# A change to a kernel

A Trainium2 kernel in raw Bass. Each change is traced through the code before it is run; then its result is given, and at the end why.

## The inputs

From the reference program:

~~~python
D_MODEL = 1024
BATCH = 1
SEQ = 1024
DEPTH = 2
DEC_BATCH = 8
DEC_SEQ = 1
PAST_LEN = 4096
PAGE_SIZE = 128
N_META = 16
N_A_LAYERS = DEPTH // 2
N_B_LAYERS = DEPTH - N_A_LAYERS
HG_HEADS = 8
HG_KDIM = 128
HG_VDIM = D_MODEL // HG_HEADS
HG_FDIM = HG_HEADS * HG_KDIM
HG_CHUNK = 64
LB_FLOOR = 1e-30
MLA_HEADS = 8
KV_LORA = 256
Q_LORA = 384
NOPE_DIM = 128
ROPE_DIM = 64
V_DIM = 128
ROPE_THETA = 10000.0
ATTN_SCALE = (NOPE_DIM + ROPE_DIM) ** -0.5
Q_BLOCK = 128
MASK_VALUE = -1e30
D_FF = 4 * D_MODEL
EPS = 1e-6
kernel_name = "yoco_hgrn2_mla_decoder_step"
~~~

The reference program's inputs, by name, type and shape:

~~~text
x_prompt: float32 [1, 1024, 1024]
x_sample: float32 [8, 1, 1024]
state_hgrn: float32 [1, 8, 8, 128, 128]
cache_ckv: float32 [320, 128, 256]
cache_krope: float32 [320, 128, 64]
page_table: int32 [8, 32]
meta_tokens: float32 [16, 1024]
norm_mix: float32 [2, 1024]
norm_mlp: float32 [2, 1024]
norm_final: float32 [1024]
hg_wq: float32 [1, 1024, 1024]
hg_wf: float32 [1, 1024, 1024]
hg_wi: float32 [1, 1024, 1024]
hg_wg: float32 [1, 1024, 1024]
hg_gnorm: float32 [1, 1024]
hg_wo: float32 [1, 1024, 1024]
hg_lower_bounds: float32 [1, 1024]
norm_kv: float32 [1024]
w_dkv: float32 [1024, 256]
kv_norm: float32 [256]
w_kr: float32 [1024, 64]
w_uk: float32 [256, 8, 128]
w_uv: float32 [256, 8, 128]
w_dq: float32 [1, 1024, 384]
q_norm: float32 [1, 384]
w_uq: float32 [1, 384, 8, 192]
w_o: float32 [1, 1024, 1024]
w_up: float32 [2, 1024, 4096]
w_down: float32 [2, 4096, 1024]
~~~

## The kernel

This version passes the check below. Parts that the changes do not touch are left out, as marked.

~~~python
from contextlib import ExitStack
import numpy as np
import concourse.bass as bass
from concourse import mybir
F32 = mybir.dt.float32
F32R = mybir.dt.float32r
I32 = mybir.dt.int32
ALU = mybir.AluOpType
ACT = mybir.ActivationFunctionType
AX = mybir.AxisListType
P = 128
D = 1024
KD = D // P
SEQ, N_META, DEC = 1024, 16, 8
PROMPT = N_META + SEQ
NTOK = PROMPT + DEC
NB = 3
TC = 350
T = NB * TC
NT = -(-NTOK // P)
FULL = PROMPT // P
TAIL = PROMPT - FULL * P
LAST = NTOK - FULL * P
ONE = TAIL + DEC
HEADS = 8
KV, QL, NOPE, ROPE = 256, 384, 128, 64
KC, KQ = KV // P, QL // P
# ... lines 28 to 53 left out
def passing_sem(k, name):
    handle = k.passing.enter_context(k.nc.semaphore(name))
    k.passing_sems.append(handle)
    return handle
def setup(nc, ctx, dram):
    k = Core()
    k.nc, k.dram = nc, dram
    def sb(name, shape, dt=F32):
        return ctx.enter_context(nc.sbuf_tensor(name, shape, dt))
    def sem(name):
        return ctx.enter_context(nc.semaphore(name))
# ... lines 65 to 75 left out
    k.rstd = sb("rstd", [P, T])
    k.ident = sb("ident", [P, P])
    k.ones = sb("ones", [P, P])
    k.eps = sb("eps", [P, 1])
    k.g_mix = sb("g_mix", [P, 2, KD])
    k.g_mlp = sb("g_mlp", [P, 2, KD])
    k.g_kv = sb("g_kv", [P, KD])
    k.g_q = sb("g_q", [P, KQ])
    k.mlp_sems = {}
    k.lasting_sem = sem
    k.passing = ctx.enter_context(ExitStack())
    k.passing_sems = []
    assert k.h_at % 32 == 0 and k.w_raw_at % 32 == 0
    k.G = ctx.enter_context(nc.psum_tensor("G", [P, 2, NB, 512], F32))
    k.M = ctx.enter_context(nc.psum_tensor("M", [P, 2, 512], F32))
# ... lines 91 to 95 left out
    k.g_done = sem("g_done")
    k.g_free = sem("g_free")
# ... lines 98 to 101 left out
    k.sq_ready = sem("sq_ready")
    k.sq_added = sem("sq_added")
    k.root_ready = sem("root_ready")
    k.rstd_ready = sem("rstd_ready")
    k.hi_ready = sem("hi_ready")
    k.x_ready = sem("x_ready")
    k.stored = sem("stored")
    k.uk_in = sem("uk_in")
    k.q_one = sb("q_one", [P, HEADS, ONE])
    k.qr_one = sb("qr_one", [ROPE, HEADS, ONE])
# ... lines 112 to 117 stand in the diff
    k.n_norm = k.n_sq = k.n_x = 0
    k.n_stored = 0
    k.w_held = False
    k.n_scaled = 0
    return k
def wait_apart(k, eng, sem, value):
    eng.wait_ge(sem, value)
    eng.sem_inc(k.passed, 1)
def split_blocks(k, pool, count, widths=(WB, WB), first=0, n0=None):
    nc, n0, per = k.nc, (k.n_w if n0 is None else n0) + first, len(widths)
    assert n0 % 2 == 0 and per % 2 == 0 and count % per == 0
    with pool.Fori(0, count // per) as i:
        for j, width in enumerate(widths):
# ... lines 131 to 136 left out
            nc.gpsimd.tensor_tensor(low, raw, high, ALU.subtract).then_inc(k.w_split, 1)
def split_block(k, pool, n, width):
# ... lines 139 to 144 left out
    nc.gpsimd.tensor_tensor(low, raw, high, ALU.subtract).then_inc(k.w_split, 1)
# ... lines 146 to 150 left out
def split_scaled(k, pool, n, width, gain, count):
# ... lines 152 to 155 left out
    nc.gpsimd.tensor_tensor(rows, rows, gain.unsqueeze(2).broadcast_to([P, KD, width]), ALU.mult).then_inc(k.w_scaled, 1)
# ... lines 157 to 160 left out
    nc.gpsimd.tensor_tensor(low, raw, high, ALU.subtract).then_inc(k.w_split, 1)
def load_block(k, sp, n, slot, nk, width, src):
    sp.wait_ge(k.w_split, n + 1)
    dst = k.w_raw[:, slot, 0:nk * width].rearrange("p (t n) -> p t n", t=nk)
    sp.dma_start(dst, src).then_inc(k.w_loaded[slot], 16)
# ... lines 166 to 184 left out
def norm_act_tile(k, act, t, src, gain, sq, hi, n_sq):
    nc = k.nc
    if t >= 2:
        act.wait_ge(k.sq_added, n_sq + t - 1)
    nc.scalar.activation(sq(t), src(t), ACT.Square).then_inc(k.sq_ready, 1)
    if gain:
        nc.scalar.activation(hi[:, t, :], src(t), ACT.Copy, scale=gain(t)).then_inc(k.hi_ready, 1)
    else:
        nc.scalar.activation(hi[:, t, :], src(t), ACT.Copy).then_inc(k.hi_ready, 1)
def norm_act_root(k, act, width, root, g):
    act.wait_ge(k.g_done, g + 1)
    k.nc.scalar.activation(in3(root), tile(k, g % 2), ACT.Sqrt, bias=k.eps[:, 0:1],
                           scale=1.0 / width).then_inc(k.root_ready, 1)
def norm_act(k, act, src, gain, nk, sq, hi, width, root, g, n_sq, n_x):
    for t in range(nk):
        norm_act_tile(k, act, t, src, gain, lambda t: sq[:, t % 2, :], hi, n_sq)
    norm_act_root(k, act, width, root, g)
def norm_dve_tile(k, dve, t, src, gain, sq, hi, lo, total, n_sq, n_x):
    nc = k.nc
    dve.wait_ge(k.sq_ready, n_sq + t + 1)
    if t == 0:
        nc.vector.tensor_copy(total, sq(t)).then_inc(k.sq_added, 1)
    else:
        dve.wait_ge(k.sq_added, n_sq + t)
        nc.vector.tensor_tensor(total, total, sq(t), ALU.add).then_inc(k.sq_added, 1)
    dve.wait_ge(k.hi_ready, n_x + t + 1)
    if gain:
        nc.vector.scalar_tensor_tensor(out=lo[:, t, :], in0=src(t), scalar=gain(t), in1=hi[:, t, :],
                                       op0=ALU.mult, op1=ALU.subtract).then_inc(k.x_ready, 1)
    else:
        nc.vector.tensor_tensor(lo[:, t, :], src(t), hi[:, t, :], ALU.subtract).then_inc(k.x_ready, 1)
def norm_dve_root(k, dve, root, rstd, n_norm):
    dve.wait_ge(k.root_ready, n_norm + 1)
    dve.sem_inc(k.g_free, 1)
    k.nc.vector.reciprocal(rstd, root).then_inc(k.rstd_ready, 1)
    dve.wait_ge(k.rstd_ready, n_norm + 1)
def norm_dve(k, dve, src, gain, nk, sq, hi, lo, total, root, rstd, g, n_sq, n_x, n_norm):
    for t in range(nk):
        norm_dve_tile(k, dve, t, src, gain, lambda t: sq[:, t % 2, :], hi, lo, total, n_sq, n_x)
    norm_dve_root(k, dve, root, rstd, n_norm)
def norm_pe(k, pe, nk, total, g, n_sq):
    pe.wait_ge(k.sq_added, n_sq + nk)
    if g >= 2:
        pe.wait_ge(k.g_free, g - 1)
    for c in range(NB):
        last = k.nc.tensor.matmul(k.G[:, g % 2, c, 0:TC], k.ones[:, :], total[:, c * TC:(c + 1) * TC],
                                  start=True, stop=True)
    last.then_inc(k.g_done, 1)
def load_tokens(k):
    nc, dr = k.nc, k.dram
    xp = dr["x_prompt"][0]
    head = P - N_META
    with ExitStack() as mem:
        x_in = mem.enter_context(nc.sbuf_tensor("x_in", [P, NT, D], F32))
        table = mem.enter_context(nc.sbuf_tensor("table", [P, DEC], I32))
        quarter = mem.enter_context(nc.sbuf_tensor("quarter", [P, 2, DEC], I32))
        table_in, numbered = passing_sem(k, "table_in"), passing_sem(k, "numbered")
        first, last, consts, ident_in, filled = (passing_sem(k, n) for n in (
# ... lines 243 to 252 stand in the diff
                sp.dma_start(x_in[0:N_META, 0, :], dr["meta_tokens"]).then_inc(first, 16)
                sp.dma_start(x_in[N_META:P, 0, :], xp[0:head, :]).then_inc(first, 16)
                for j, (a, b) in enumerate(pairs):
                    sp.dma_start(x_in[:, a:b, :], xp[head + (a - 1) * P:head + (b - 1) * P, :].rearrange(
# ... lines 257 to 263 stand in the diff
            def _(act):
                act.dma_start(k.ident[:, :], dr["ident"]).then_inc(ident_in, 16)
# ... lines 266 to 284 stand in the diff
                pe.wait_ge(ident_in, 16)
                pe.sem_inc(k.w_used, 2)
                for t in range(NT):
                    if t == 0:
                        pe.wait_ge(first, 32)
                    if t % 2 == 1 and t < FULL:
                        pe.wait_ge(middle[t // 2], 16)
                    if t == FULL:
                        pe.wait_ge(last, 32)
                    if t >= 2:
                        pe.wait_ge(k.g_free, t - 1)
                    n = P if t < FULL else LAST
                    for f in range(KD):
                        ins = pe.transpose(k.G[:, t % 2, f // 4, (f % 4) * P:(f % 4) * P + n],
                                           x_in[0:n, t, f * P:(f + 1) * P], k.ident[0:n, 0:n])
                    ins.then_inc(k.g_done, 1)
                pe.wait_ge(k.g_done, NT)
                pe.sem_inc(k.m_free[0], 1)
                pe.sem_inc(k.m_free[1], 1)
            @block.vector
            def _(dve):
# ... lines 306 to 311 stand in the diff
                dve.wait_ge(numbered, 2 * (P // PAGES) + 1)
# ... lines 313 to 325 stand in the diff
UNIT_NAMES = ("v0 v1 i0 i1 v2 i2 i3 i4 i5 half whole0 whole1 k0 k1 k2 kv0 kv1 kv2 one0 one1 "
              "late o0 o1 o2 sums back0 back1 back2").split()
UNIT_AT = {name: u for u, name in enumerate(UNIT_NAMES)}
assert len(UNIT_NAMES) == M_HEAD
LATE = DEC // 2
SIDE = 32
SIDES = P // SIDE
# ... lines 333 to 350 left out
def hgrn(k, w_out):
    nc, dr = k.nc, k.dram
# ... lines 353 to 355 left out
    w0, g0, m0, sq0, x0, nn0 = k.n_w, k.n_g, k.n_m, k.n_sq, k.n_x, k.n_norm
# ... lines 357 to 369 left out
    with ExitStack() as mem:
        def sb(name, shape, dt=F32):
            return mem.enter_context(nc.sbuf_tensor(name, shape, dt))
# ... lines 373 to 376 left out
        qf = sb("qf", [P, 2, T])
        q_new, f_new = qf[:, 0, :], qf[:, 1, :]
        k_new, v_new, z_new, sig = (sb(n, [P, T]) for n in ("k_new", "v_new", "z_new", "sig"))
        Q, K, o_head = (sb(n, [P, T]) for n in ("Q", "K", "o_head"))
        gates = sb("gates", [P, n_gates])
        v_tok, k_tok = (sb(n, [P, NT, P]) for n in ("v_tok", "k_tok"))
        A = sb("A", [P, NT, P])
        A_side = sb("A_side", [P, FULL, SIDE])
        ident_side = sb("ident_side", [P, SIDE])
        S = sb("S", [P, NT + 1, P])
        s_old, s_new = (sb(n, [P, DEC, P]) for n in ("s_old", "s_new"))
        k_one = sb("k_one", [P, DEC, P])
        f_dec = sb("f_dec", [P, DEC])
        pick = sb("pick", [NB * SIDE, NB, P])
# ... lines 391 to 397 stand in the diff
        x_hi = sb("h_x_hi", [P, KD, T], F32R)
        x_lo_at = nc.sbuf_base
        x_lo = sb("h_x_lo", [P, KD, T], F32R)
        assert x_lo_at % 32 == 0
        o_back = nc.alloc_sbuf_tensor_at("o_back", [P, KD, T], F32, offset=x_lo_at)
        w_out0, g_out0, x_out0 = w0 + 4 * HEADS, g0 + 1 + 4 * HEADS, x0 + KD
        m.place(base, x_lo_at - X_BYTES, base + 2 * X_BYTES, ua_total[:, 0:2, :], k.xg_hi, k.xg_lo,
                g_out0 + KD + n_tiles - 1)
        def sem(n):
# ... lines 407 to 412 stand in the diff
        level = sem("level")
        v_there, k_there = sem("v_tok"), sem("k_tok")
        k_one_there = sem("k_one")
        states = sem("states")
        o_there = sem("o_head")
# ... lines 418 to 429 left out
        with nc.Block() as block:
            @block.sync
            def _(sp):
                def head(i):
                    for slot, w in enumerate((wq, wf, wi, wg)):
                        load_block(k, sp, i * 4 + w0 + slot, slot % 2, KD, P, rows_of(w, KD, i * P, P))
                def store(h):
                    sp.wait_ge(o_ready, h + 1)
                    sp.dma_start(o_scratch[bass.ds(h, 1)].rearrange("o p t -> (o p) t"),
                                 o_head[:, :]).then_inc(o_stored, 16)
# ... lines 440 to 445 stand in the diff
                    store(i - 2)
                def load_early(j):
                    load_block(k, sp, w_out0 + j, j % 2, n_early, P, rows_of(w_out, n_early, EARLY_TILES[j] * P, P))
                def load_last(j, first, count):
                    load_block(k, sp, w_out0 + j, j % 2, 1, count * P,
                               rows_of(w_out, 1, EARLY_TILES[first] * P, count * P, n_early * P))
# ... lines 452 to 455 left out
                sp.wait_ge(k.g_done, g_out0)
# ... lines 457 to 467 left out
                m.sp(sp, lambda t: sp.wait_ge(k.g_free, FINAL_ADD[t] + g_out0))
            @block.gpsimd
            def _(pool):
                for n in range(1, 5):
                    split_block(k, pool, w0 + n, WB)
                for n in range(5, 4 * HEADS):
# ... lines 474 to 479 stand in the diff
                x = act_parts(x_hi, x_lo)
                def gemm_tile(i, j, t):
                    n, g = i * 4 + w0 + j, i * 4 + g0 + 1 + j
                    if t == 0:
                        pe.wait_ge(k.w_split, n + 3)
                        pe.wait_ge(k.g_free, g - 1)
                        free_block(k, pe, g)
                    ins = products(nc, banks(k, (g0 + 1 + j) % 2), w_parts(k, j % 2, P), x, (t,), KD)
                    if t == KD - 1:
                        ins.then_inc(k.g_done, 1)
# ... lines 490 to 493 left out
                def small(h, u, makers):
# ... lines 495 to 499 left out
                def turns(h, u, a, src):
                    small(h, u, [lambda m, c=c: pe.transpose(
                        m[0:P if c < FULL else LAST, (c % 4) * P:(c % 4 + 1) * P],
                        src[:, chunk(c, P if c < FULL else LAST)], k.ident[:, :])
                        for c in range(4 * a, min(4 * a + 4, NT))])
# ... lines 505 to 507 left out
                def inner_scores(h, u, lhs, rhs, tail):
                    makers = [lambda m, c=c, j=j: part(m, j * SIDE, c * SIDE, lhs, c * P + j * SIDE, rhs,
                                                       c * P + j * SIDE, SIDE)
                              for c in range(FULL) for j in range(SIDES)]
                    if tail:
                        makers.append(lambda m: part(m, 0, FULL * SIDE, lhs, FULL * P, rhs, FULL * P, TAIL))
                    small(h, u, makers)
                def half_scores(h, u):
                    small(h, u, [lambda m, c=c, b=b: part(m, (2 * b + c % 2) * SIDE, c // 2 * SIDE, K,
                                                          c * P + b * 64, Q, c * P + b * 64 + SIDE, SIDE)
                                 for c in range(FULL) for b in range(2)])
                def whole_scores(h, u):
                    for a in range(2):
                        small(h, f"{u}{a}", [lambda m, c=c: part(m, c % 2 * 64, c % 4 // 2 * 64, K, c * P, Q, c * P + 64, 64)
                                         for c in range(4 * a, 4 * a + 4)])
                def outputs(m, c, n):
                    out = m[:, (c % 4) * P:(c % 4) * P + n]
                    ins = nc.tensor.matmul(out, v_tok[0:n, c, :], A[0:n, c, 0:n], start=True, stop=(c == 0))
                    if c > 0:
                        ins = nc.tensor.matmul(out, S[:, c, :], Q[:, chunk(c, n)], start=False, stop=True)
# ... lines 528 to 602 left out
                def out_product(g, w, head, start, stop):
# ... lines 604 to 608 left out
                    if stop:
                        last.then_inc(k.g_done, 1)
                def early_step(step):
                    j, a = step // n_early, step % n_early
                    n, g, head = w_out0 + j, g_out0 + j, EARLY_HEADS[a]
                    if a == 0:
                        pe.wait_ge(k.w_split, n + 3)
                        pe.wait_ge(k.g_free, g - 1)
                        free_block(k, pe, g)
                    if j == 0:
                        pe.wait_ge(k.x_ready, x_out0 + a + 1)
                    out_product(g, lambda part: w_parts(k, j % 2, P)(part, head), head, a == 0, a == n_early - 1)
                def begin(n, g):
                    pe.wait_ge(k.w_split, n + 3)
                    pe.wait_ge(k.g_free, g - 1)
                    free_block(k, pe, g)
                def whole(j, g):
                    begin(w_out0 + j, g)
                    for head in (*EARLY_HEADS, HEADS - 1):
                        if head == HEADS - 1:
                            pe.wait_ge(k.x_ready, x_out0 + HEADS)
                        out_product(g, lambda part: w_parts(k, j % 2, P)(part, head), head, head == EARLY_HEADS[0],
                                    head == HEADS - 1)
                def last_head(a):
# ... lines 633 to 635 left out
                    pe.wait_ge(k.g_free, g - 1)
# ... lines 637 to 643 left out
                whole(n_tiles, g_out0 + n_tiles)
                for a in range(n_tiles):
                    last_head(a)
                for a in range(2):
                    whole(n_tiles + 3 + a, g_out0 + 2 * n_tiles + 1 + a)
                free_block(k, pe, g_out0 + KD + n_tiles)
                k.w_held = False
                m.pe(pe)
# ... lines 652 to 659 stand in the diff
                for dst, src in ((lb[:, :, 0], dr["hg_lower_bounds"][0]), (g_head[:, :], dr["hg_gnorm"][0])):
                    act.dma_start(dst, src.rearrange("(t p) -> p t", p=P),
                                  allow_slow_non_contiguous=True).then_inc(consts, 16)
                norm_act_root(k, act, D, root, g0)
                def load_states(h):
                    act.dma_start(s_old[:, :, :], dr["state_hgrn"][0, :, bass.ds(h, 1)].rearrange(
                        "b o k v -> k (b o) v")).then_inc(s_loaded, 16)
                def evac(i, j):
# ... lines 668 to 670 left out
                    elif j == 1:
                        act.wait_ge(lin, i * 3 + 2)
                        nc.scalar.activation(k_new[:, :], f_new, ACT.Sigmoid, scale=-1.0)
# ... lines 674 to 677 left out
                def from_turns(h, u, a, dst):
                    b, n = use(h, u)
                    act.wait_ge(k.m_done, n + 1)
                    if a < 2:
                        nc.scalar.activation(dst[:, 4 * a:4 * a + 4, :],
                                             k.M[:, b, :].rearrange("p (c n) -> p c n", n=P),
                                             ACT.Copy).then_inc(k.m_free[b], 1)
                    else:
                        nc.scalar.activation(dst[0:LAST, FULL, :], k.M[0:LAST, b, 0:P],
                                             ACT.Copy).then_inc(k.m_free[b], 1)
                def out_of(h, u, at, width):
                    b, n = use(h, u)
                    act.wait_ge(k.m_done, n + 1)
                    nc.scalar.activation(o_head[:, at:at + width], k.M[:, b, 0:width], ACT.Copy).then_inc(k.m_free[b], 1)
                def unit_out(h, u):
                    act.wait_ge(k.m_free[UNIT_AT[u] % 2], freed(h, u) + 1)
                def rec(h, slot):
                    if slot == 0:
                        if isinstance(h, int):
                            act.wait_ge(k.g_done, g_out0)
                            high(EARLY_HEADS[0])
                        wait_apart(k, act, gated, h + 1)
                        nc.scalar.activation(f_dec[:, :], f_new[:, PROMPT:NTOK], ACT.Copy).then_inc(f_there, 1)
                        nc.scalar.activation(Q[:, PROMPT:T], q_new[:, PROMPT:T], ACT.Copy).then_inc(f_there, 1)
                        from_turns(h, "v0", 0, v_tok)
                        from_turns(h, "v1", 1, v_tok)
                    elif slot == 2:
# ... lines 705 to 707 left out
                        act.sem_inc(v_there, 1)
# ... lines 709 to 727 left out
                    elif slot == 8:
# ... lines 729 to 732 left out
                        act.sem_inc(k_there, 1)
                    elif slot == 9:
                        from_turns(h, "k2", 2, k_tok)
                        unit_out(h, "k2")
                        act.sem_inc(k_there, 1)
                    elif slot == 12:
                        act.wait_ge(states, h + 1)
                        act.dma_start(dr["state_hgrn_prompt"][0, 0, bass.ds(h, 1)].rearrange(
                            "o k v -> (o k) v"), S[:, NT, :]).then_inc(s_stored, 16)
# ... lines 742 to 745 left out
                        if isinstance(h, int):
                            act.wait_ge(k.x_ready, x_out0 + 1)
# ... lines 748 to 752 left out
                    elif slot == 13:
# ... lines 754 to 756 left out
                        nc.scalar.activation(sig[:, :], o_head[:, :], ACT.Square).then_inc(o_there, 1)
                    elif slot == 14:
                        b, n = use(h, "sums")
                        act.wait_ge(k.m_done, n + 1)
                        nc.scalar.activation(root_rows, k.M[0:NB * SIDE, b, 0:TC], ACT.Sqrt,
                                             bias=k.eps[0:NB * SIDE, 0:1], scale=1.0 / P).then_inc(k.m_free[b], 1)
                        unit_out(h, "sums")
                        act.sem_inc(rooted, 1)
# ... lines 765 to 771 left out
                act.sem_inc(s_stored, 32)
# ... lines 773 to 777 left out
                def high(head):
# ... lines 779 to 783 left out
                    nc.scalar.activation(x_hi[:, head, :], src, ACT.Copy).then_inc(k.hi_ready, 1)
                h = HEADS - 1
                for slot in range(SLOTS):
                    rec(h, slot)
                    if slot == 0:
                        for head in EARLY_HEADS[1:]:
                            high(head)
                    elif slot == 3:
# ... lines 792 to 816 stand in the diff
                link(nc.vector.reciprocal(share, e))
                link(nc.vector.tensor_tensor(share, share, e, ALU.mult))
                link(nc.vector.tensor_tensor(e, share, share, ALU.subtract))
                link(nc.vector.tensor_scalar(rest, e, -1.0, 1.0, ALU.mult, ALU.add))
                link(nc.vector.tensor_scalar(floor, e, LB_FLOOR, None, ALU.max))
                def take(i, j):
                    g = i * 4 + g0 + 1 + j
                    dst = (q_new, f_new, v_new[:, :], z_new[:, :])[j]
                    dve.wait_ge(k.g_done, g + 1)
                    ins = nc.vector.tensor_tensor(in3(dst), tile(k, (g0 + 1 + j) % 2), in3(k.rstd[:, :]),
                                                  ALU.mult)
                    ins.then_inc(k.g_free, 1)
                    dve.wait_ge(k.g_free, g + 1)
                    dve.sem_inc(staged if j == 2 else lin, 1)
                def gate(i, j):
# ... lines 832 to 834 left out
                    elif j == 1:
# ... lines 836 to 839 left out
                        dve.sem_inc(gated, 1)
# ... lines 841 to 853 left out
                def select(h, u, li, tail):
# ... lines 855 to 858 left out
                    if li < 0:
                        mask = ident_side[:, :].unsqueeze(1).broadcast_to([P, FULL, SIDE])
                        link_apart(nc.vector.tensor_tensor(last, last_src, k.ident[0:TAIL, 0:TAIL], ALU.mult))
# ... lines 862 to 874 left out
                def rec(h, slot):
                    if 1 <= slot <= len(LEVELS):
# ... lines 877 to 898 left out
                        dve.sem_inc(level, 1)
                        if li == INNER:
                            spread(h)
                    elif slot in (9, 10):
# ... lines 903 to 909 left out
                        whole, tail_gates = blocks_of(P), blocks_of(TAIL)
                        for c in range(4) if slot == 9 else range(4, NT):
# ... lines 912 to 921 left out
                            if c % 4 == 3 or c == FULL:
                                dve.sem_inc(k.m_free[b], 1)
                    elif slot == 11:
# ... lines 925 to 935 left out
                        dve.sem_inc(states, 1)
# ... lines 937 to 941 left out
                    elif slot == 14:
                        dve.wait_ge(rooted, h + 1)
                        link(nc.vector.reciprocal(root_rows, root_rows))
                        dve.sem_inc(inverted, 1)
                    elif slot == 15:
# ... lines 947 to 953 left out
                        dve.sem_inc(o_ready, 1)
# ... lines 955 to 957 left out
                def prepare_queries():
                    link(nc.vector.tensor_tensor(Q[:, 0:PROMPT], q_new[:, 0:PROMPT], f_new[:, 0:PROMPT], ALU.mult))
                    dve.sem_inc(level, 1)
                def weight_low(h, j):
                    dve.wait_ge(k.w_hi_done, h * 4 + w0 + 4 + j + 1)
                    nc.vector.tensor_tensor(k.w_lo[:, j % 2, :], k.w_raw[:, j % 2, :], k.w_hi[:, j % 2, :],
                                            ALU.subtract).then_inc(k.w_split, 1)
# ... lines 965 to 995 left out
                def low(n):
                    head = EARLY_HEADS[n] if n < n_early else HEADS - 1
                    src = o_head[:, :] if head >= HEADS - 2 else o_back[:, head, :]
                    dve.wait_ge(k.hi_ready, x_out0 + n + 1)
                    nc.vector.tensor_tensor(x_lo[:, head, :], src, x_hi[:, head, :],
                                            ALU.subtract).then_inc(k.x_ready, 1)
# ... lines 1002 to 1024 left out
def free_block(k, pe, g):
    pe.wait_ge(k.g_done, g)
    pe.sem_inc(k.w_used, 1)
def first_product(k, pe, n, g, slot, g_slot, x, x0, nk, width, norm=None, tiles=None):
    if k.w_held:
        pe.sem_inc(k.w_used, 1)
    pe.wait_ge(k.w_split, n + 3)
    pe.wait_ge(k.g_free, g - 1)
    tiles = tiles or tuple(range(nk))
    for i, t in enumerate(tiles):
        if norm and i == nk - 1:
            norm()
        pe.wait_ge(k.x_ready, x0 + i + 1)
        last = products(k.nc, banks(k, g_slot), w_parts(k, slot, width), x, (t,), nk, tiles[0], tiles[-1])
    last.then_inc(k.g_done, 1)
    k.w_held = True
def block_product(k, pe, n, g, slot, g_slot, x, nk, width, at=(0,), m=P, own=False):
    pe.wait_ge(k.w_split, n + 3)
    for j, col in enumerate(at):
        pe.wait_ge(k.g_free, g + j - 1)
# ... lines 1045 to 1048 left out
        last = products(k.nc, outs, w, x, range(1, nk), nk)
        last.then_inc(k.g_done, 1)
    if own:
        free_block(k, pe, g + len(at))
def add_tile(k, dve, g, g_slot, t):
    dve.wait_ge(k.g_done, g + 1)
    h = k.h[:, bass.ds(t, 1), :].rearrange("p o (c n) -> p (o c) n", c=NB)
    k.nc.vector.tensor_tensor(h, h, tile(k, g_slot), ALU.add).then_inc(k.g_free, 1)
# ... lines 1057 to 1075 left out
def in_steps(early, late, middle=(), last=(), first=()):
# ... lines 1077 to 1083 left out
def product_order():
    out = []
    for i in range(PAIRS + 1):
        middle = (("P3", 1), ("P2", 0)) if i == 1 else (("P2", 0), ("P3", 1))
# ... lines 1088 to 1182 left out
class Mlp:
    def __init__(self, k, layer, latent_next=False):
# ... lines 1185 to 1190 left out
        self.up_done, self.early_out, self.taken, self.quarter, self.squared = (
            sem(n) for n in ("up_done", "early_out", "taken", "quarter", "squared"))
# ... lines 1193 to 1211 left out
        self.ua, self.x_hi, self.x_lo = ua, x_hi, x_lo
# ... lines 1213 to 1228 left out
        self.sq = at("sq", [P, 2, HALF], F32, tail_at)
# ... lines 1230 to 1255 left out
        self.total = k.rstd[:, 0:2 * HALF].rearrange("p (c n) -> p c n", c=2)
# ... lines 1257 to 1286 left out
        src = self.up[:, col * P:(col + 1) * P].rearrange("(j two p) n -> p two j n", two=2, p=P)[:, row, :, :]
# ... lines 1288 to 1295 left out
    def store(self, sp, x, p):
        n = QUARTERS[x, p]
        sp.wait_ge(self.squared, self.at("squared", n))
# ... lines 1299 to 1303 left out
    def load_piece(self, sp, n):
        _, g, u = DOWN[n]
        for x, dst in zip(RAW_OF[down_weight(n)], (self.d_raw, self.d_spare)):
# ... lines 1307 to 1309 left out
            sp.dma_start(dst[n % D_SLOTS][:, :, :], src).then_inc(self.piece_in[n % D_SLOTS], 16)
    def load_operand(self, sp, x, g):
# ... lines 1312 to 1316 left out
        src = self.k.kept_a[g * 2 * KH:(g + 1) * 2 * KH, :, c * HALF:(c + 1) * HALF].rearrange(
            "(j two) p n -> p two j n", two=2)[:, row, :, :]
        dst = self.t1_raw if where == "hi" else self.op_raw[name]
# ... lines 1320 to 1372 left out
        last = PAIRS - 1
# ... lines 1374 to 1424 left out
    def act(self, act, final):
        k, nc = self.k, self.k.nc
        copy = ACT.Copy
        def high_scaled(x, j, t, c):
            nc.scalar.activation(self.op_hi[x][:, j, :], self.side(t, c), copy,
                                 scale=self.gain(t)).then_inc(self.x_high, 1)
        def exact(x, j, t, c):
            nc.scalar.activation(self.op_raw[x][:, j, :], self.side(t, c), copy,
                                 scale=self.gain(t)).then_inc(self.x_high, 1)
# ... lines 1434 to 1448 left out
        def early(e, x, p):
# ... lines 1450 to 1452 left out
            dst = self.early[e][:, :].rearrange("p (c n) -> p c n", c=2)
# ... lines 1454 to 1485 left out
        def root(c):
# ... lines 1487 to 1574 left out
        last = PAIRS - 1
# ... lines 1576 to 1603 left out
        def product(x, p, slot, first=False):
# ... lines 1605 to 1673 left out
        last = PAIRS - 1
# ... lines 1675 to 1768 left out
    def norm_add(self, dve, i):
        k, total = self.k, self.k.rstd[:, :]
# ... lines 1771 to 1781 left out
    def dve(self, dve):
# ... lines 1783 to 1785 left out
        def scale(ring, src, c):
# ... lines 1787 to 1927 left out
        last = PAIRS - 1
# ... lines 1929 to 1950 left out
def alloc_keys(k, mem):
    keys = Keys()
    def sb(name, shape, dt=F32):
        return mem.enter_context(k.nc.sbuf_tensor(name, shape, dt))
# ... lines 1955 to 1969 left out
        last = k.nc.tensor.matmul(k.G[0:ROPE, g[1], c, 0:TC], rot, src[:, c * TC:(c + 1) * TC],
                                  start=True, stop=True)
# ... lines 1972 to 1974 left out
def latents(k, keys, m):
    nc, dr = k.nc, k.dram
    w0, g0, m0, sq0, x0, nn0 = k.n_w, k.n_g, k.n_m, k.n_sq - KD, k.n_x - KD, k.n_norm
# ... lines 1978 to 1982 left out
    with ExitStack() as mem:
        def sb(name, shape, dt=F32):
            return mem.enter_context(nc.sbuf_tensor(name, shape, dt))
# ... lines 1986 to 1993 left out
        sq = scratch[:, 0:2 * T].rearrange("p (a n) -> p a n", a=2)
        total = scratch[:, 2 * T:3 * T]
        tok = scratch[:, 0:NT * (KV + ROPE)].rearrange("p (t n) -> p t n", t=NT)
        g_c = sb("g_c", [P, KC])
        csq, csq_added, c_root, c_done, c_hi, kr_lin, roped, kr_hi, consts, tok_there = (
# ... lines 1999 to 2001 left out
        with nc.Block() as block:
# ... lines 2003 to 2025 left out
            def _(act):
# ... lines 2027 to 2032 left out
                act.dma_start(g_c[:, :], dr["kv_norm"].rearrange("(t p) -> p t", p=P),
                              allow_slow_non_contiguous=True).then_inc(consts, 16)
# ... lines 2035 to 2039 left out
                nc.scalar.activation(in3(total[:, :]), tile(k, (g0 + G_CN) % 2), ACT.Sqrt, bias=k.eps[:, 0:1],
                                     scale=1.0 / KV).then_inc(c_root, 1)
# ... lines 2042 to 2187 left out
def prompt_attention(k, keys, scratch):
    nc, dr = k.nc, k.dram
    w0, sq0, x0 = k.n_w, k.n_sq, k.n_x
# ... lines 2191 to 2242 left out
    with ExitStack() as mem:
        def sb(name, shape, dt=F32):
            return mem.enter_context(nc.sbuf_tensor(name, shape, dt))
# ... lines 2246 to 2257 left out
        top, bottom, total, share = (sb("a_" + n, [P, 4]) for n in ("top", "bottom", "total", "share"))
        def sem(n):
            return k.sem("a_" + n)
        consts, rope_half = sem("consts"), sem("rope_half")
# ... lines 2262 to 2285 left out
        with nc.Block() as block:
            @block.sync
            def _(sp):
# ... lines 2289 to 2296 left out
                def load_rope(b, p):
                    sp.wait_ge(k.w_split, w0 + b + 1)
                    dst = k.w_raw[:, b % 2, 0:KQ * P].rearrange("p (t o n) -> p t o n", t=KQ, n=ROPE)
# ... lines 2300 to 2433 left out
            def _(act):
# ... lines 2435 to 2451 left out
                def exps(s):
# ... lines 2453 to 2456 left out
                    nc.scalar.activation(prob[:, s % 2, 0:n_keys], slot(s)[:, 0:n_keys], ACT.Exp,
                                         bias=bottom[:, s % 4:s % 4 + 1], scale=ATTN_SCALE,
                                         accum_out=total[:, s % 4:s % 4 + 1]).then_inc(exp_there, 1)
# ... lines 2460 to 2482 left out
                nc.scalar.activation(root_rows, k.M[0:NB * SIDE, 0, 0:TC], ACT.Sqrt, bias=k.eps[0:NB * SIDE, 0:1],
                                     scale=1.0 / QL).then_inc(rooted, 1)
# ... lines 2485 to 2628 left out
EARLY = SEQ // (SPAN * P)
# ... lines 2630 to 2634 left out
HEAD_ORDER = (2, 3, 4, 5, 6, 7, 0, 1)
# ... lines 2636 to 2640 left out
def sample_attention(k, scratch):
    nc, dr = k.nc, k.dram
    every = DEC * CHUNKS
    steps = EARLY + every
    with ExitStack() as mem:
        def sb(name, shape, dt=F32):
            return mem.enter_context(nc.sbuf_tensor(name, shape, dt))
# ... lines 2648 to 2740 left out
        with nc.Block() as block:
# ... lines 2742 to 2788 left out
            def _(act):
# ... lines 2790 to 2797 left out
                def exps(n):
# ... lines 2799 to 2801 left out
                    nc.scalar.activation(prob[:, :], S, ACT.Exp, bias=bottom[:, n % 2:n % 2 + 1], scale=ATTN_SCALE,
                                         accum_out=stat(sums, tail_sums, n)).then_inc(exped, 1)
# ... lines 2804 to 2818 left out
                nc.scalar.activation(tail_prob, tail_prob, ACT.Exp, bias=tail_stat[:, 0:1], scale=ATTN_SCALE,
                                     accum_out=tail_sums[:, EARLY:EARLY + 1]).then_inc(tail_exped, 1)
# ... lines 2821 to 2848 left out
            def _(pe):
# ... lines 2850 to 2919 left out
                def piece(n, t, thirds):
                    first, last = t == HEAD_ORDER[0], t == HEAD_ORDER[-1]
# ... lines 2922 to 3212 left out
def finish(k):
    nc, dr = k.nc, k.dram
# ... lines 3215 to 3217 left out
    with ExitStack() as mem:
        def sb(name, shape, dt=F32):
            return mem.enter_context(nc.sbuf_tensor(name, shape, dt))
        gain, squares, y = sb("y_gain", [P, D]), sb("y_squares", [P, D]), sb("y", [P, NT, D])
        total, root, inverse = (sb("y_" + n, [P, NT]) for n in ("total", "root", "inverse"))
        stored, y_there, consts, summed, rooted = (k.sem("y_" + n) for n in (
# ... lines 3224 to 3228 left out
        with nc.Block() as block:
# ... lines 3230 to 3242 left out
            def _(act):
                act.dma_start(gain[:, :], dr["norm_final"].unsqueeze(0).broadcast_to([P, D])).then_inc(consts, 16)
                for t in range(NT):
                    n = P if t < FULL else LAST
                    act.wait_ge(k.g_done, g0 + t + 1)
                    nc.scalar.activation(halves(squares[0:n, :]), turned(t), ACT.Square,
                                         accum_out=total[0:n, t:t + 1]).then_inc(summed, 1)
                    act.wait_ge(summed, t + 1)
                    nc.scalar.activation(root[0:n, t:t + 1], total[0:n, t:t + 1], ACT.Sqrt, bias=k.eps[0:n, 0:1],
                                         scale=1.0 / D).then_inc(rooted, 1)
# ... lines 3253 to 3276 left out
def program(nc, dram):
    with ExitStack() as ctx:
# ... lines 3279 to 3282 left out
        with ExitStack() as mem:
# ... lines 3284 to 3287 left out
            mem.enter_context(nc.sbuf_tensor("xg_room", [P, 2 * KD, T], F32R))
# ... lines 3289 to 3332 left out
    for n, shape in OUTPUTS.items():
# ... lines 3334 to 3339 left out
~~~

## The check

Each version is built for the chip and then run in the instruction-level simulator with its race detector on. The run must end, and the outputs must be finite and agree with the reference within bounds. A version can fail by a data race, a semaphore race, a deadlock, NaN or inf, wrong values, a read of memory that it has not written, or a refusal by the build. The simulator fills memory that was never written with NaN and refuses most reads of bytes that still belong to an earlier tile. The race detector takes semaphore waits and drains, with what follows from them, as order. Queue order serves between TensorE's matmuls and transposes, except in the row-tile case below; on another engine it does not order a compute instruction's write after an earlier compute instruction's read, whatever the distance. It also counts as data races, when nothing orders them, two engines on one PSUM bank and 32-partition quadrant, reads included; two matmuls from different row tiles of one tiling mode into one bank and quadrant; and two Pool instructions in which different Q7 cores both read or both write the same 16 partitions, the cores being counted from each operand's start partition. A wait on an engine's compute instruction covers its earlier compute instructions. Most reads of SBUF or PSUM bytes last written under another tensor's name are refused, padding included.

## Change 1, to the kernel above

~~~diff
--- before.py
+++ after.py
@@ -112,6 +112,7 @@
     k.ckv_one = sb("ckv_one", [P, KC, ONE])
     k.kr_one = sb("kr_one", [ROPE, ONE])
     k.page_rows = sb("page_rows", [P, 2, DEC], I32)
+    k.tok_squares = sb("tok_squares", [P, NT])
     k.n_dve = 0
     k.n_w = k.n_g = k.n_m = 0
     k.m_read = [1, 1]
@@ -243,10 +244,7 @@
             "x_first", "x_last", "consts", "ident_in", "filled"))
         pairs = [(t, min(t + 2, FULL)) for t in range(1, FULL, 2)]
         middle = [passing_sem(k, f"x_middle{j}") for j in range(len(pairs))]
-        small = [(k.g_kv, dr["norm_kv"].rearrange("(t p) -> p t", p=P)),
-                 (k.g_q, dr["q_norm"][0].rearrange("(t p) -> p t", p=P))]
-        small += [(k.g_mix[:, j, :], dr["norm_mix"][j].rearrange("(t p) -> p t", p=P)) for j in range(2)]
-        small += [(k.g_mlp[:, j, :], dr["norm_mlp"][j].rearrange("(t p) -> p t", p=P)) for j in range(2)]
+        x_squares = mem.enter_context(nc.sbuf_tensor("x_squares", [P, D], F32))
         with nc.Block() as block:
             @block.sync
             def _(sp):
@@ -257,7 +255,7 @@
                         "(t p) d -> p t d", p=P)).then_inc(middle[j], 16)
                 sp.dma_start(x_in[0:TAIL, FULL, :], xp[SEQ - TAIL:SEQ, :]).then_inc(last, 16)
                 sp.dma_start(x_in[TAIL:LAST, FULL, :], dr["x_sample"][:, 0, :]).then_inc(last, 16)
-                sp.wait_ge(filled, 3)
+                sp.wait_ge(filled, 4)
                 for j, w in enumerate((dr["hg_wq"][0], dr["hg_wf"][0])):
                     load_block(k, sp, j, j, KD, P, rows_of(w, KD, 0, P))
             @block.scalar
@@ -266,19 +264,29 @@
                 for j in range(P // PAGES):
                     act.dma_start(table[j * PAGES:(j + 1) * PAGES, :], dr["page_table"].rearrange("b n -> n b"),
                                   allow_slow_non_contiguous=True).then_inc(table_in, 16)
-                for dst, src in small:
-                    act.dma_start(dst[:, :] if dst.shape != src.shape else dst, src,
-                                  allow_slow_non_contiguous=True).then_inc(consts, 16)
-                act.wait_ge(filled, 3)
-                nc.scalar.activation(k.rstd[:, 0:1], k.eps[:, 0:1], ACT.Square).then_inc(consts, 16)
-                act.wait_ge(consts, 16 * len(small) + 16)
+                act.dma_start(k.g_mix[:, 0, :], dr["norm_mix"][0].rearrange("(t p) -> p t", p=P),
+                              allow_slow_non_contiguous=True).then_inc(consts, 16)
+                act.wait_ge(filled, 4)
+                for t in range(NT):
+                    n = P if t < FULL else LAST
+                    if t == 0:
+                        act.wait_ge(first, 32)
+                    if t % 2 == 1 and t < FULL:
+                        act.wait_ge(middle[t // 2], 16)
+                    if t == FULL:
+                        act.wait_ge(last, 32)
+                    nc.scalar.activation(x_squares[0:n, :], x_in[0:n, t, :], ACT.Square,
+                                         accum_out=k.tok_squares[0:n, t:t + 1]).then_inc(consts, 1)
+                act.wait_ge(consts, 16 + NT)
+                act.sem_inc(k.sq_ready, KD)
             @block.gpsimd
             def _(pool):
                 nc.gpsimd.memset(k.ones[:, :], 1.0).then_inc(k.w_split, 2)
                 nc.gpsimd.memset(k.eps[:, :], EPS).then_inc(filled, 1)
+                nc.gpsimd.memset(k.tok_squares[:, :], 0.0).then_inc(filled, 1)
                 nc.gpsimd.memset(k.w_raw[:, :, :], 0.0).then_inc(filled, 1)
                 nc.gpsimd.memset(k.h[:, :, NTOK:T], 0.0).then_inc(filled, 1)
-                pool.wait_ge(filled, 3)
+                pool.wait_ge(filled, 4)
                 split_block(k, pool, 0, WB)
             @block.tensor
             def _(pe):
@@ -306,6 +314,13 @@
                 for j in range(P // PAGES):
                     for c in range(2):
                         nc.vector.memset(quarter[j * PAGES:(j + 1) * PAGES, c, :], 2 * j + c).then_inc(numbered, 1)
+                for t in range(NT):
+                    n = P if t < FULL else LAST
+                    dve.wait_ge(k.g_done, t + 1)
+                    nc.vector.tensor_copy(
+                        k.h[:, :, t * P:t * P + n],
+                        k.G[:, t % 2, 0:2, :].rearrange("p b (f n) -> p (b f) n", n=P)[:, :, 0:n]
+                    ).then_inc(k.g_free, 1)
                 dve.wait_ge(numbered, 2 * (P // PAGES))
                 dve.wait_ge(table_in, 16 * (P // PAGES))
                 nc.vector.tensor_scalar(table[:, :], table[:, :], 8, None, ALU.mult).then_inc(numbered, 1)
@@ -313,13 +328,6 @@
                 for c in range(2):
                     nc.vector.tensor_tensor(k.page_rows[:, c, :], table[:, :], quarter[:, c, :],
                                             ALU.add).then_inc(numbered, 1)
-                for t in range(NT):
-                    n = P if t < FULL else LAST
-                    dve.wait_ge(k.g_done, t + 1)
-                    nc.vector.tensor_copy(
-                        k.h[:, :, t * P:t * P + n],
-                        k.G[:, t % 2, 0:2, :].rearrange("p b (f n) -> p (b f) n", n=P)[:, :, 0:n]
-                    ).then_inc(k.g_free, 1)
                 dve.wait_ge(numbered, 2 * (P // PAGES) + 3)
         k.n_g += NT
 M_HEAD = 28
@@ -391,7 +399,7 @@
         level_mask = sb("level_mask", [P, INNER, SIDE], I32)
         lb = sb("lb", [P, KD, 5])
         g_head = sb("g_head", [P, KD])
-        total, root, sq = K, Q, qf
+        total, root = K, Q
         root_rows = k_one[0:NB * SIDE, :, :].rearrange("p b n -> p (b n)")[:, 0:TC]
         if nc.sbuf_base < base + 2 * X_BYTES + NB * T * 4:
             sb("h_gap", [P, (base + 2 * X_BYTES + NB * T * 4 - nc.sbuf_base) // 4])
@@ -407,6 +415,9 @@
             return passing_sem(k, "h_" + n)
         back = [sem(f"back{h}") for h in range(n_early - 1)]
         consts = sem("consts")
+        gains = [(k.g_kv[:, :], dr["norm_kv"]), (k.g_q[:, :], dr["q_norm"][0]), (k.g_mix[:, 1, :], dr["norm_mix"][1])]
+        gains += [(k.g_mlp[:, j, :], dr["norm_mlp"][j]) for j in range(2)]
+        all_consts = (SIDES + 2 + len(gains)) * 16
         lin = sem("lin")
         sigd = sem("sig")
         staged = sem("staged")
@@ -440,6 +451,9 @@
                 sp.sem_inc(o_stored, 16)
                 for slot, w in ((2, wi), (3, wg)):
                     load_block(k, sp, w0 + slot, slot % 2, KD, P, rows_of(w, KD, 0, P))
+                for dst, src in gains:
+                    sp.dma_start(dst, src.rearrange("(t p) -> p t", p=P),
+                                 allow_slow_non_contiguous=True).then_inc(consts, 16)
                 head(1)
                 with sp.Fori(2, HEADS) as i:
                     head(i)
@@ -474,6 +488,7 @@
                     cast_block(k, pool, w0 + n, WB)
                 for n, width in enumerate(OUT_WIDTHS):
                     (split_block if n else cast_block)(k, pool, w0 + 4 * HEADS + n, width)
+                pool.wait_ge(consts, all_consts)
                 m.pool(pool)
             @block.tensor
             def _(pe):
@@ -652,8 +667,8 @@
             @block.scalar
             def _(act):
                 for t in range(KD):
-                    norm_act_tile(k, act, t, lambda t: k.h[:, t, :], lambda t: k.g_mix[:, 0, t:t + 1],
-                                  lambda t: sq[:, t % 2, :], x_hi, sq0)
+                    nc.scalar.activation(x_hi[:, t, :], k.h[:, t, :], ACT.Copy,
+                                         scale=k.g_mix[:, 0, t:t + 1]).then_inc(k.hi_ready, 1)
                 for j in range(SIDES):
                     at = slice(j * SIDE, (j + 1) * SIDE)
                     act.dma_start(level_mask[at, :, :], dr["level_mask"][at, 0:INNER, at]).then_inc(consts, 16)
@@ -792,25 +807,35 @@
                         evac(h, 3)
                 high(h)
                 act.wait_ge(s_stored, 32 * HEADS + 32)
+                act.wait_ge(consts, all_consts)
                 m.act(act, lambda t: act.wait_ge(k.g_free, FINAL_ADD[t] + g_out0))
             @block.vector
             def _(dve):
                 link = Chain(dve, k.dve_chain, k.n_dve)
+                whole = total[:, 0:FULL * P].rearrange("p (t n) -> p t n", n=P)
+                nc.vector.tensor_tensor(whole, k.ident[:, :].unsqueeze(1).broadcast_to([P, FULL, P]),
+                                        k.tok_squares[:, 0:FULL].unsqueeze(2).broadcast_to([P, FULL, P]),
+                                        ALU.mult).then_inc(k.sq_added, KD - 1)
+                nc.vector.tensor_tensor(total[:, FULL * P:T], k.ident[:, 0:T - FULL * P],
+                                        k.tok_squares[:, FULL:NT].broadcast_to([P, T - FULL * P]),
+                                        ALU.mult).then_inc(k.sq_added, 1)
+                for t in range(KD):
+                    dve.wait_ge(k.hi_ready, x0 + t + 1)
+                    nc.vector.scalar_tensor_tensor(out=x_lo[:, t, :], in0=k.h[:, t, :], scalar=k.g_mix[:, 0, t:t + 1],
+                                                   in1=x_hi[:, t, :], op0=ALU.mult,
+                                                   op1=ALU.subtract).then_inc(k.x_ready, 1)
                 nc.vector.memset(o_head[:, NTOK:T], 0.0).then_inc(zeroed, 1)
                 nc.vector.memset(A[:, :, :], 0.0).then_inc(zeroed, 1)
                 for j in range(SIDES):
                     at = slice(j * SIDE, (j + 1) * SIDE)
                     nc.vector.tensor_copy(ident_side[at, :], k.ident[at, at]).then_inc(zeroed, 1)
-                for t in range(KD):
-                    norm_dve_tile(k, dve, t, lambda t: k.h[:, t, :], lambda t: k.g_mix[:, 0, t:t + 1],
-                                  lambda t: sq[:, t % 2, :], x_hi, x_lo, total[:, :], sq0, x0)
                 nc.vector.memset(pick[:, :, :], 0.0).then_inc(zeroed, 1)
                 dve.wait_ge(zeroed, 3 + SIDES)
                 for c in range(NB):
                     nc.vector.memset(pick[c * SIDE:(c + 1) * SIDE, c, :], 1.0 / SIDE).then_inc(zeroed, 1)
                 dve.wait_ge(zeroed, 3 + SIDES + NB)
                 norm_dve_root(k, dve, root[:, :], k.rstd[:, :], nn0)
-                dve.wait_ge(consts, (SIDES + 2) * 16)
+                dve.wait_ge(consts, all_consts)
                 raw, e, share, rest, floor = (lb[:, :, j] for j in range(5))
                 link(nc.vector.tensor_tensor(e, raw, raw, ALU.subtract))
                 link(nc.vector.tensor_scalar(e, e, 1.0, None, ALU.add))
~~~

### Trace

1. Hunks in order.
- setup adds `k.tok_squares` [128, 9] F32.
- load_tokens drops the list `small` and adds `x_squares` [128, 1024], one buffer with no slot index.
- SP waits `filled` 4 instead of 3.
- ACT loads only `g_mix[:, 0, :]`, then squares nine token tiles with `accum_out` and raises `sq_ready` by 8.
- Pool gains a memset of `tok_squares`.
- DVE copies G into `k.h` before the page arithmetic.
- In hgrn, `sq` goes, `gains` and `all_consts` appear, and SP issues five gain DMAs.
- Pool, ACT and DVE wait for `all_consts`.
- ACT only makes x_hi. DVE builds a diagonal `total` in K and computes x_lo in its own loop.

2. Constants: NTOK = 1048, T = 1050, NT = 9, FULL = 8, TAIL = 16, LAST = 24, T - FULL*P = 26.

3. `filled`: who raises it? Pool raises it for eps, tok_squares, w_raw and the h tail, which makes 4. The SP, ACT and Pool waits all say 4. Pool's memset of `tok_squares` is therefore complete before ACT's first accumulator write, since ACT executes `act.wait_ge(filled, 4)` first.

4. ACT's inputs in load_tokens. Trip t = 0 waits `first` 32, t = 1 waits `middle[0]`, and t = 2 needs tile 2, which pair (1, 3) in the same `middle[0]` covers. Trip t = 7 waits `middle[3]`, and t = 8 waits `last` 32. These are the same conditions PE uses, and both engines only read x_in. In trip 8 n = 24, which lies within the loaded rows.

5. ACT's outputs in load_tokens: what orders them among themselves? The line is `nc.scalar.activation(x_squares[0:n, :], x_in[0:n, t, :], ACT.Square, accum_out=k.tok_squares[0:n, t:t + 1]).then_inc(consts, 1)`.
- The accumulator columns are disjoint: t = 0 writes column 0, t = 4 column 4, t = 8 column 8.
- The elementwise output is not. Trip 0 writes x_squares partitions 0-127, bytes 0-4095. Trip 1 writes exactly those bytes again, as does every trip to 7, and trip 8 rewrites partitions 0-23.
- Between trips 0 and 1 stands only `middle[0]`, a wait on a DMA that says nothing of ACT's write. Between trips 1 and 2 there is no wait at all. The sole wait on `consts` is `act.wait_ge(consts, 16 + NT)` after the loop.

6. Does ACT's queue order those writes? The check takes waits and drains as order and lets queue order serve between TensorE's matmuls and transposes, except in the row-tile case; ACT is given no such allowance. The Trainium skill's PSUM page calls the ScalarE queue strict FIFO, but issue order alone does not show the check that the earlier write is complete. The printed code shows the contrast. On DVE, `memset(pick[:, :, :], 0.0)` is followed by `dve.wait_ge(zeroed, 3 + SIDES)` before the overlapping pick memsets, a pure write-after-write. In `finish`, `squares` is rewritten only after `act.wait_ge(summed, t + 1)`. Here two writes of the same bytes have no such wait. The values would be harmless, since nobody reads x_squares, but the accesses are unordered.

7. `consts` in load_tokens: one DMA gives 16 and nine activations give 9, total 25, and the wait is 25. Only the full total meets it. The following `sem_inc(k.sq_ready, KD)` supplies the eight counts that the removed norm_act_tile calls gave.

8. DVE reorder: do the copies still complete? Copy t waits `g_done` t + 1 and raises `g_free`; PE at t = 2 waits `g_free` 1. Neither PE nor DVE needs the table for this. The final `dve.wait_ge(numbered, 2 * (P // PAGES) + 3)` comes after the copies and covers them too. No cycle appears.

9. Is `total` right? `whole[p, t, n] = ident[p, n] * tok_squares[p, t]`, so the ones matmul yields tok_squares[n, t] in column 128t + n. The tail writes K columns 1024-1049 from column 8; rows 24 and 25 are zero by the Pool memset, so their roots are finite. All 1050 columns are written, under the name K. `sq_added` gets 7 then 1, and norm_pe's wait for 8 needs both. Broadcast operands with step 0 in SBUF suit VectorE.

10. Are tok_squares and k.h visible in hgrn? ACT waited for its squares before leaving the first block. The passing ACT tile 0 read k.h with no wait in hgrn, so ordering must come with the block end; its code is not printed.

11. x_hi and x_lo: DVE waits `hi_ready` x0 + t + 1 before reading x_hi tile t, as the removed helper did. The gain `g_mix[:, 0, :]` reaches DVE through ACT's `consts` wait and then `hi_ready`. DMAs into `g_mix[:, 1, :]` touch other bytes.

12. hgrn `consts`: four level_mask DMAs, two from lb and g_head, five gains, so 11 * 16 = 176 = `all_consts`. Could DVE's wait block SP? The gains follow loads 2 and 3, which wait `w_split` 3 and 4, met by Pool's blocks 0 and 1. Those need no DVE work in the printed lines. `zeroed` reaches 1 + 1 + 4 + 1 = 7 before the pick pieces, equal to 3 + SIDES.

13. Removed work: `k.rstd[:, 0:1]` was a throwaway write, and reciprocal rewrites all of rstd before its use. The dropped `sq` alias leaves qf to be filled by `take`. Space grows by 36 bytes lasting plus 4 KiB beside the 36 KiB x_in; the total is not printed.

14. Weighing: semaphore counts, values and initialisation close. The one open fault is step 5: nine ACT writes to one x_squares buffer without a wait between them, met on every schedule in the first block. The residual doubt is whether the detector accepts in-order write-after-write on ACT. The forecast is a data race on x_squares.

Verdict before the run: it fails with a data race (chance of passing: 35 in 100).

### Result

The version was refused by the build.

~~~text
AssertionError: SBUF tensor xg_hi_a_247 offset=82084 not aligned to 32
  line 3362, in kernel: program(nc, dram)
  line 3309, in program: m = hgrn(k, dram["hg_wo"][0])
  line 382, in hgrn: k.xg_hi, k.xg_lo = (nc.alloc_sbuf_tensor_at(f"xg_{n}_a", [P, KD, T], F32R, offset=base + nth * X_BYTES)
  line 382, in <genexpr>: k.xg_hi, k.xg_lo = (nc.alloc_sbuf_tensor_at(f"xg_{n}_a", [P, KD, T], F32R, offset=base + nth * X_BYTES)
~~~

## Trying a fix

The build refuses the SBUF tensor `xg_hi_a_247`, placed in `hgrn` at `offset=base + nth * X_BYTES`, because 82084 is not a multiple of 32: 32 * 2565 = 82080, remainder 4. The change's lasting tensor `k.tok_squares` is [128, 9] F32, so it takes 9 * 4 = 36 bytes per partition, which is also 4 past a multiple of 32. Without it the offset would be 82048 = 32 * 2564. The setting of `base` is left out; likely it follows the lasting allocations. `x_squares` adds 4096 bytes, a multiple of 32, and leaves with its block. The repair can make the lasting growth a multiple of 32. Widening `k.tok_squares` to 16 columns gives 64 bytes and restores every later placement, where padding only at `base` could leave other placements shifted. No other new tensor has the slip.

~~~diff
--- before.py
+++ after.py
@@ -113,5 +113,5 @@
     k.kr_one = sb("kr_one", [ROPE, ONE])
     k.page_rows = sb("page_rows", [P, 2, DEC], I32)
-    k.tok_squares = sb("tok_squares", [P, NT])
+    k.tok_squares = sb("tok_squares", [P, 16])
     k.n_dve = 0
     k.n_w = k.n_g = k.n_m = 0
~~~

The offset becomes 82048 + 64 = 82112 = 32 * 2566, so this refusal goes. Pool's memset covers all 16 columns, and every reader names columns 0 to 8, so no count or value changes. The tensor costs 28 bytes more, against an unprinted space total. The larger risk is the fault the refusal hid: the nine unseparated ACT writes to `x_squares` from step 5, if the detector rejects queue order there. That keeps the chance moderate. Chance of passing: 57 in 100.

The patched version failed with a data race.

~~~text
RaceCondition: Single-core race (core 0)
WRITE(x_squares) without proper synchronization with prior op WRITE(x_squares) which is Activation instruction #7, but this WRITE is only synchronized with Activation instructions through #0.
Prior Instruction I-75 : ACT Activation wait:S[x_first]>=32 out=[dt.float32@x_squares_set:[[1024, 128], [1, 1024]], dt.float32@tok_squares_set:[[16, 128], [1, 1]]] in=[dt.float32@x_in_set:[[9216, 128], [1, 1024]], 0, 1, 0] func=ActivationFunctionType.Square  update:S[consts]++1
Current Instruction I-77 : ACT Activation wait:S[x_middle0]>=16 out=[dt.float32@x_squares_set:[[1024, 128], [1, 1024]], dt.float32@tok_squares_set+1:[[16, 128], [1, 1]]] in=[dt.float32@x_in_set+1024:[[9216, 128], [1, 1024]], 0, 1, 0] func=ActivationFunctionType.Square  update:S[consts]++1
~~~

### A second try, on top of the first

The first cause was right: the build accepts the placements, and the race that the refusal hid now shows, the one named in step 5. The prior instruction I-75 is trip 0's Square, which waits `x_first` 32 and writes 1024 elements on 128 partitions of `x_squares`. The current I-77 is trip 1's, which waits only `x_middle0` 16 and writes the same bytes. That wait concerns a DMA, so I-77 is synchronized with Activation instructions through #0, while I-75 is #7. The accumulator outputs are apart, columns 0 and 1. All eight such pairs of trips need order. The DMA of `g_mix` gives `consts` 16 and each Square 1, so a wait for `16 + t` before trip t covers every earlier Square. It keeps one buffer, where nine would cost 36 KiB.

~~~diff
--- before.py
+++ after.py
@@ -276,4 +276,5 @@
                     if t == FULL:
                         act.wait_ge(last, 32)
+                    act.wait_ge(consts, 16 + t)
                     nc.scalar.activation(x_squares[0:n, :], x_in[0:n, t, :], ACT.Square,
                                          accum_out=k.tok_squares[0:n, t:t + 1]).then_inc(consts, 1)
~~~

Before trip t exactly 16 + t increments can exist, so the wait admits no substitute: the DMA and all earlier Squares have finished. Trip t's own increment comes after its wait. Trip 0 waits 16, trip 8 waits 24, and the final wait for 25 stands. No other engine depends on this in a cycle, since the DMA needs nothing from ACT's loop. A further hidden fault in `hgrn`, in its diagonal total or gain loads, remains possible but unseen. Chance of passing: 80 in 100.

The patched version passed the check.

The run passes and bears out both patches together: the 32-byte alignment was needed, and the nine Squares were the fault behind it; the patched version was not run on a chip. The new wait gives the order that the check asked for. Nothing reads `x_squares`, so the order of these writes decides no value that is used. No Square now starts before the earlier ones are done, and trip 0 also waits for the `g_mix` DMA.

## Why change 1 failed

A tensor placed at a fixed SBUF offset has to start at a multiple of 32; the refusal states it, and the printed asserts hold `k.h_at`, `k.w_raw_at` and `x_lo_at` to it. The kernel before the change had no `k.tok_squares`, so nothing disturbed the sum.

The second rule is that two ACT writes of the same bytes need a wait or a drain between them, because the check does not take queue order on that engine. The earlier kernel had no `x_squares`.

On a chip. The build refuses this version, so no program exists and nothing reaches a chip.

The trace in hindsight. Step 13 is true as far as it goes, but it stopped short: "Space grows by 36 bytes lasting plus 4 KiB beside the 36 KiB x_in; the total is not printed." It had the deciding number and tested it only as space. The printed `assert k.h_at % 32 == 0 and k.w_raw_at % 32 == 0`, and in hgrn `assert x_lo_at % 32 == 0` on `x_lo_at = nc.sbuf_base` ahead of `nc.alloc_sbuf_tensor_at`, show that the offsets at which tensors are placed have to be multiples of 32 and that this is not automatic.

Step 14 then called step 5 "The one open fault", which was false: the misaligned offset was open too, and a build refusal precedes any run. The verdict was right that the version fails and wrong about how. Steps 5 and 6 were right about the race, which the first try's run reported once the build went through; that also settles step 14's doubt about write-after-write on ACT.

To carry over. When a change adds, drops or resizes SBUF tensors whose space counts toward the offset at which another tensor is placed, take that offset after the change modulo the required alignment, however small the change.
